# A change to a kernel

A Trainium2 kernel in raw Bass for eight cores. Each change is traced through the code before it is run; then its result is given, and at the end why.

## The inputs

From the reference program:

~~~python
D_MODEL = 1024
BATCH = 1
SEQ = 512
DEPTH = 1
D_MIX = D_MODEL
M_HEADS = 4
M_DH = D_MODEL // 8
M_WIDTH = M_HEADS * M_DH
CONV_W = 4
CHUNK = 64
A_HEADS = 8
A_DH = D_MODEL // 16
A_WIDTH = A_HEADS * A_DH
IDX_HEADS = 8
IDX_DH = 64
TOPK_MAX = 256
Q_BLOCK = 128
P_HEADS = 8
N_KEYS = 128
N_EXPERTS = N_KEYS * N_KEYS
P_DK = 128
P_TOPK = 16
P_TOK_BLOCK = 128
EPS = 1e-6
_COL_SIZES = (M_WIDTH, M_WIDTH, M_WIDTH, M_WIDTH, M_HEADS, M_HEADS,
              A_WIDTH, A_DH, A_DH, IDX_HEADS * IDX_DH, IDX_DH, IDX_HEADS)
D_IN = 4 * M_WIDTH + 2 * M_HEADS + A_WIDTH + 2 * A_DH + IDX_HEADS * IDX_DH + IDX_DH + IDX_HEADS
F_GATE_OFFSET = 4 * M_WIDTH + M_HEADS
kernel_name = "hymba_mlstm_dsa_peer_block"
_drawn_inputs = setup_inputs
def setup_inputs(seed: int = 0) -> dict:
    key = jax.random.key(seed)
    ks = jax.random.split(key, 20)
    f32 = jnp.float32
    D = D_MODEL
    nrm = lambda k, s: jax.random.normal(k, s, f32)
    x = nrm(ks[0], (BATCH, SEQ, D))
    c = nrm(ks[1], (BATCH, D))
    w_ada = nrm(ks[2], (DEPTH, D, 6 * D)) * (0.5 * D ** -0.5)
    b_ada = nrm(ks[3], (DEPTH, 6 * D)) * 0.02
    norm1_g = 1.0 + 0.02 * nrm(ks[4], (DEPTH, D))
    w_in = nrm(ks[5], (DEPTH, D, D_IN)) * D ** -0.5
    f_bias = jnp.linspace(3.0, 6.0, M_HEADS, dtype=f32)
    b_in = (0.02 * nrm(ks[6], (DEPTH, D_IN))).at[:, F_GATE_OFFSET:F_GATE_OFFSET + M_HEADS].add(f_bias)
    conv_qk = nrm(ks[7], (DEPTH, CONV_W, 2 * M_WIDTH)) * CONV_W ** -0.5
    out_norm_m = 1.0 + 0.02 * nrm(ks[8], (DEPTH, M_WIDTH))
    out_norm_a = 1.0 + 0.02 * nrm(ks[9], (DEPTH, A_WIDTH))
    w_out = nrm(ks[10], (DEPTH, D_MIX, D)) * D_MIX ** -0.5
    norm2_g = 1.0 + 0.02 * nrm(ks[11], (DEPTH, D))
    w_peer_q = nrm(ks[12], (DEPTH, D, P_HEADS * P_DK)) * D ** -0.5
    peer_sub_keys = nrm(ks[13], (DEPTH, P_HEADS, 2, N_KEYS, P_DK // 2)) * (P_DK // 2) ** -0.5
    peer_u = nrm(ks[14], (DEPTH, N_EXPERTS, D)) * D ** -0.5
    peer_v = nrm(ks[15], (DEPTH, N_EXPERTS, D)) * P_HEADS ** -0.5
    final_g = 1.0 + 0.02 * nrm(ks[16], (D,))
    return {"x": x, "c": c, "w_ada": w_ada, "b_ada": b_ada, "norm1_g": norm1_g,
            "w_in": w_in, "b_in": b_in, "conv_qk": conv_qk, "out_norm_m": out_norm_m,
            "out_norm_a": out_norm_a, "w_out": w_out, "norm2_g": norm2_g,
            "w_peer_q": w_peer_q, "peer_sub_keys": peer_sub_keys, "peer_u": peer_u,
            "peer_v": peer_v, "final_g": final_g}
def setup_inputs(seed=0):
    import zlib
    import numpy as np
    out = dict(_drawn_inputs(seed))
    spreads = {}
    factors = {'norm1_g': 4.634,
     'out_norm_m': 79.053,
     'out_norm_a': 49.317,
     'norm2_g': 25.204,
     'final_g': 26.175}
    for name, (base, spread) in spreads.items():
        noise = np.random.default_rng([zlib.crc32(name.encode()), seed]).standard_normal(out[name].shape)
        drawn = base * np.exp(spread * noise) if base else spread * noise
        out[name] = __import__('jax').numpy.asarray(drawn.astype(out[name].dtype))
    for name, factor in factors.items():
        out[name] = (out[name] * factor).astype(out[name].dtype)
    return out
~~~

## The kernel

This version passes the check below. Parts that the changes do not touch are left out, as marked.

~~~python
import concourse.bass as bass
from concourse import mybir
from contextlib import ExitStack
CORES = 8
D = 1024
T = 512
P = 128
KB = D // P
NT = T // P
OWN = T // CORES
OWN0 = T - OWN
CONV_W = 4
WIN0 = OWN0 - 4
WIN = T - WIN0
M_HEADS, M_DH = 4, 128
A_HEADS, A_DH = 8, 64
PAIRS = A_HEADS // 2
# ... lines 18 to 20 left out
NEG, TAKEN = -1e30, -3e30
# ... lines 22 to 27 left out
C_C, C_SC1, C_SH1, C_G1, C_SC2, C_SH2, C_N1, C_N2 = (8 * n for n in range(8))
C_QA, C_IA, C_MK, C_MISC, C_MQ, C_MO = 64, 72, 73, 77, 78, 82
C_CONVQ, C_CONVK = 86, 102
# ... lines 31 to 37 stand in the diff
    slot = (7, 8, 4, 5, 0, 1, 2, 3)[n - ADA_G1]
    return slot, slot if slot >= 7 else slot + ADA_SLOTS
# ... lines 40 to 46 stand in the diff
SLOTS = PAIRS * P_TOPK
APART = 2
WHOLE = SLOTS - APART
class Steps:
    def __init__(self, eng, sem):
        self.eng, self.sem, self.n = eng, sem, 0
    def did(self, ins):
        ins.then_inc(self.sem, 1)
        self.n += 1
# ... lines 56 to 58 left out
    def do(self, ins):
        self.did(ins)
        self.settle()
def build_layer(nc, x_in, cols_in, rows_in, ada_in, w_a, w_qo, w_v, g2_in, wout_in, wq_in, keys_in, experts, out):
    fp32, fp32r, u32 = mybir.dt.float32, mybir.dt.float32r, mybir.dt.uint32
    ALU, ACT, AX = mybir.AluOpType, mybir.ActivationFunctionType, mybir.AxisListType
    BASE = 16512
    def at(name, shape, offset, dt=fp32):
        size = 4
        for n in shape[1:]:
            size *= n
        assert BASE + offset + size <= 229344, (name, offset, size)
        return nc.alloc_sbuf_tensor_at(name, shape, dt, offset=BASE + offset)
# ... lines 72 to 80 left out
    decay = at("decay", [P, NT, M_HEADS, OWN], 10240)
# ... lines 82 to 89 left out
    wq = at("wq", [P, PAIRS, KB, 256], A1)
    ring_more = at("ring_more", [P, RING - BASE_RING, 2 * D], A1)
    ada_wide = at("ada_wide", [P, WIDE_SLOTS, D], A1 + 8192)
    A2 = A1 + 32768
    scaled = at("scaled", [P, 2, T], A2)
    row_src = at("row_src", [1, R_G2], A2 + 4096)
    ada_early = at("ada_early", [P, ADA_SLOTS - ADA_RING, D], A2 + 12288)
    wout = at("wout", [P, KB, D], A2)
# ... lines 98 to 105 stand in the diff
    hm = at("hm", [OWN, M_HEADS, M_DH], A3 + 14368)
    hm_sq = at("hm_sq", [OWN, M_HEADS, M_DH], A3 + 16416)
    proj = at("proj", [P, D // 2], A3 + 16416)
    cat = at("cat", [P, KB, OWN], A3 + 18464)
    x2_tok = at("x2_tok", [P, D // 2], A3)
    g2_bc = at("g2_bc", [P, D // 2], A3 + 4096)
# ... lines 112 to 114 left out
    A4 = A3 + 26624
# ... lines 116 to 128 left out
    score = at("score", [P, T], A4 + 31904)
# ... lines 130 to 133 left out
    wv_hi = at("wv_hi", [P, WV_SLOTS, T], A4 + 40224, fp32r)
# ... lines 135 to 145 left out
    x2_sq = at("x2_sq", [P, KB, OWN], A4 + 25728)
    x2_amp = at("x2_amp", [P, KB, OWN + 1], A4 + 20480)
# ... lines 148 to 154 stand in the diff
    def packer(start, end):
        free = [start]
        def small(name, shape, dt=fp32):
            n = 4
            for k in shape[1:]:
                n *= k
            n = (n + 31) // 32 * 32
            free[0] += n
            assert free[0] <= end, name
            return at(name, shape, free[0] - n, dt)
        return small
    small = packer(A4 + 50464, 229344 - BASE)
    cols = small("cols", [P, C_END])
    ident = small("ident", [P, P])
    half_sum = small("half_sum", [P, P])
    ones = small("ones", [P, P])
# ... lines 171 to 177 stand in the diff
    amp1 = small("amp1", [P, KB])
    sh1 = small("sh1", [P, KB])
    g1 = small("g1", [P, KB])
    amp2 = small("amp2", [P, KB])
    sh2 = small("sh2", [P, KB])
# ... lines 183 to 188 left out
    emm = small("emm", [OWN, M_HEADS])
    den = small("den", [OWN, M_HEADS])
    hrs = small("hrs", [OWN, M_HEADS])
    wcol = small("wcol", [P, NT, M_HEADS])
# ... lines 193 to 214 left out
    bank = [nc.alloc_psum_tensor(f"bank{i}", [P, 512], fp32) for i in range(8)]
# ... lines 216 to 222 left out
    ada_bank = bank[4]
# ... lines 224 to 229 left out
    with ctx:
        names = {}
        def S(name):
            if name not in names:
                names[name] = ctx.enter_context(nc.semaphore(name))
            return names[name]
        block = ctx.enter_context(nc.Block())
        def ring_full(eng, n):
            eng.wait_ge(S(f"ring_in{n % RING}"), 16 * (n // RING + 1))
# ... lines 239 to 241 left out
        def ada_chunk(n):
            slot = ada_slot(n)[0]
            return ada_raw[:, slot, :] if slot < ADA_RING else ada_early[:, slot - ADA_RING, :]
        def ada_block(m):
            if m < ADA_RING:
                return ada_raw[:, m, :]
            if m < ADA_RING + SIDE_SLOTS:
                return ada_side[:, m - ADA_RING, :]
            if m < ADA_RING + SIDE_SLOTS + WIDE_SLOTS:
                return ada_wide[:, m - ADA_RING - SIDE_SLOTS, :]
            return ada_side[:, m - ADA_RING - SIDE_SLOTS - WIDE_SLOTS, :]
        def block_sem(m):
            if m < ADA_RING + SIDE_SLOTS:
                return f"ada_in{m}"
            wide = m - ADA_RING - SIDE_SLOTS
            return f"ada_in{ADA_SLOTS - 1 + wide // 2}" if wide < WIDE_SLOTS else block_sem(ADA_RING + wide - WIDE_SLOTS)
        def block_round(m):
            if m < ADA_RING + SIDE_SLOTS:
                return ada_round({0: 20, 1: 21, 2: 22, 3: 23, 4: 18, 5: 19, 6: 15, 7: 16}[m]) + 1
            wide = m - ADA_RING - SIDE_SLOTS
            if wide >= WIDE_SLOTS:
                return block_round(ADA_RING + wide - WIDE_SLOTS) + 1
            return ada_round(17) + 1 if wide < 2 else 1
# ... lines 265 to 267 left out
        blocks = [4 * half + j for j in range(4) for half in range(2)]
        def ada_full(eng, n):
            eng.wait_ge(S(f"ada_in{ada_slot(n)[0]}"), 16 * ada_round(n))
        @block.sync
        def _(sp):
            for k in range(4):
                sp.dma_start(x[:, 2 * k:2 * k + 2, :], x_in[:, 2 * k:2 * k + 2, :]).then_inc(S(f"xq_in{k}"), 16)
            def ada_load(n):
                slot, before = ada_slot(n)
                if before is not None:
                    sp.wait_ge(S("ada_used"), before + 1)
                sp.dma_start(ada_chunk(n), ada_in[n]).then_inc(S(f"ada_in{slot}"), 16)
            def block_load(m):
                sp.dma_start(ada_block(m), ada_in[ADA_DVE + m]).then_inc(S(block_sem(m)), 16)
            def block_pair(m):
                wide = m - ADA_RING - SIDE_SLOTS
                sp.dma_start(ada_wide[:, wide:wide + 2, :], ada_in[ADA_DVE + m:ADA_DVE + m + 2].rearrange("n p d -> p n d")
                             ).then_inc(S(block_sem(m)), 16)
            def wa_load(kb):
                if kb >= WA_SLOTS:
                    sp.wait_ge(S("a_done"), kb - WA_SLOTS + 1)
                sp.dma_start(wa_raw[:, kb % WA_SLOTS, :], w_a[kb]).then_inc(S(f"wa_in{kb % WA_SLOTS}"), 16)
            def wqo_load(kb):
                if kb >= WQO_SLOTS:
# ... lines 292 to 300 stand in the diff
                    sp.wait_ge(S("h_own"), KB)
                    sp.wait_ge(S("ada_used"), ADA_G1 + 4)
                sp.dma_start(wout[:, 2 * k:2 * k + 2, :], wout_in[:, 2 * k:2 * k + 2, :]).then_inc(S("wout_in"), 16)
            for n in range(2):
                ada_load(n)
# ... lines 306 to 319 left out
            ada_load(14)
            wa_load(5)
            ada_load(15)
            wa_load(6)
            wa_load(7)
# ... lines 325 to 352 stand in the diff
                block_load(m)
            sp.wait_ge(S("v_done"), NT)
# ... lines 355 to 373 stand in the diff
            sp.wait_ge(S("proj_done"), 1)
            wg2_load(0)
            wg2_load(1)
            sp.wait_ge(S("proj_done"), 3)
            wg2_load(2)
            wg2_load(3)
            sp.dma_start(row_end[:, :], rows_in[:, R_G2:R_END]).then_inc(S("end_in"), 16)
            sp.wait_ge(S("out_ready"), 1)
            sp.dma_start(out, y_end[:, :]).then_inc(S("out_saved"), 16)
            sp.wait_ge(S("out_saved"), 16)
        @block.gpsimd
        def _(pool):
# ... lines 386 to 402 left out
            def conv_keys(c):
                pool.wait_ge(S("taps"), c + 1)
                for back in range(1, CONV_W):
                    acc = taps[:, c % 2, 0, back:]
                    ins = pool.tensor_tensor(acc, acc, taps[:, c % 2, back, 0:T - back], ALU.add)
                    if back < CONV_W - 1:
                        own.do(ins)
                ins.then_inc(S("conv_k"), 1)
            def conv_queries():
                pool.wait_ge(S("zq_ready"), 1)
                for back in range(CONV_W):
                    tap = cols[:, C_CONVQ + 4 * (CONV_W - 1 - back):C_CONVQ + 4 * (CONV_W - back)]
                    own.did(pool.tensor_tensor(qtap[:, back, :, :], zq[:, :, 4 - back:4 - back + OWN],
                                               tap.unsqueeze(2).broadcast_to([P, M_HEADS, OWN]), ALU.mult))
                for back in range(1, CONV_W):
                    own.settle()
                    ins = pool.tensor_tensor(qtap[:, 0, :, :], qtap[:, 0, :, :], qtap[:, back, :, :], ALU.add)
# ... lines 420 to 431 stand in the diff
            pool.affine_select(out=decay[:, NT - 1, :, :], in_=decay[:, NT - 1, :, :], compare_op=ALU.is_ge, fill=0.0,
                               base=OWN, pattern=[[0, M_HEADS], [1, OWN]], channel_multiplier=-1
                               ).then_inc(S("decay_cut"), 1)
            for n in range(WHOLE):
                pair, k = divmod(n, P_TOPK)
# ... lines 437 to 442 left out
                if n >= RING:
                    pool.wait_ge(S("added"), n - RING + 1)
                elif n == BASE_RING:
                    pool.wait_ge(S("keys_dot"), 2)
                elif n > BASE_RING:
                    pool.wait_ge(S("q_dot"), n - BASE_RING + 1)
                pool.indirect_dma_start(out=ring_slot(n), out_offset=None, in_=experts,
                                        in_offset=bass.IndirectOffsetOnAxis(ap=expert[:, pair, k:k + 1], axis=0)
                                        ).then_inc(S(f"ring_in{n % RING}"), 16)
            for half in range(2):
                for n in range(WHOLE, SLOTS):
                    if half == 0:
                        pool.wait_ge(S("added"), n - RING + 1)
# ... lines 456 to 461 left out
        def _(act):
# ... lines 463 to 465 left out
            act.dma_start(cols[:, :], cols_in).then_inc(S("cols_in"), 16)
# ... lines 467 to 479 left out
            def wa_high(kb):
                act.wait_ge(S(f"wa_in{kb % WA_SLOTS}"), 16 * (kb // WA_SLOTS + 1))
                if kb >= 2:
                    act.wait_ge(S("a_done"), kb - 1)
                A(wa_hi[:, kb % 2, :], wa_raw[:, kb % WA_SLOTS, IA:], ACT.Copy).then_inc(S("wa_high"), 1)
            act.wait_ge(S("row_bc"), 4)
# ... lines 486 to 495 stand in the diff
                A(h_own[:, kb, :], scaled[:, kb % 2, WIN0:], ACT.Identity, bias=sh1[:, kb:kb + 1]
                  ).then_inc(S("h_own"), 1)
                wa_high(kb)
            def idx_relu(p):
                act.wait_ge(S("idx_dot"), p + 1)
                if p >= 2:
                    act.wait_ge(S("idx_added"), p - 1)
                A(relu[:, p % 2, :], idx_bank[p % 2][:, :], ACT.Relu).then_inc(S("idx_relu"), 1)
            def conv_taps(c):
                act.wait_ge(S("zk_masked"), 1)
                if c >= 2:
                    act.wait_ge(S("conv_k"), c - 1)
                    act.wait_ge(S("k_ready"), c - 1)
# ... lines 509 to 512 left out
            def conv_silu(c):
                act.wait_ge(S("conv_k"), c + 1)
                A(zk[:, c, :], taps[:, c % 2, 0, :], ACT.Silu).then_inc(S("k_ready"), 1)
            act.wait_ge(S("qa_done"), 1)
            A(qa_tok[:, :], bank[0][:, :], ACT.Copy).then_inc(S("tok_out"), 1)
            value_high(0)
            act.wait_ge(S("qa_done"), 2)
            A(ia[:, :], bank[1][:, :], ACT.Identity, bias=cols[:, C_IA:C_IA + 1]).then_inc(S("a_out"), 1)
            act.wait_ge(S("qa_done"), 3)
            A(zmisc[:, :], bank[6][:, :], ACT.Identity, bias=cols[:, C_MISC:C_MISC + 1]).then_inc(S("a_out"), 1)
            def keys_out(c):
                A(zk[:, c, :], k_bank[c][:, :], ACT.Identity, bias=cols[:, C_MK + c:C_MK + c + 1]).then_inc(S("zk_ready"), 1)
# ... lines 525 to 531 stand in the diff
            keys_out(0)
            idx_relu(2)
            idx_relu(3)
# ... lines 535 to 548 stand in the diff
            conv_taps(2)
            value_high(5)
            conv_silu(1)
# ... lines 552 to 558 stand in the diff
            act.wait_ge(S("col_tr"), 1)
            A(wcol[:, :, :], gate_bank[:, 0:16].rearrange("p (j h) -> p j h", j=NT), ACT.Copy).then_inc(S("wcol"), 1)
            A(emm[:, :], gate_bank[0:OWN, 16:20], ACT.Copy).then_inc(S("wcol"), 1)
            act.wait_ge(S("tok_tr"), 2)
# ... lines 563 to 578 stand in the diff
                  accum_out=s_sum[:, p:p + 1]).then_inc(S("p_ready"), 1)
# ... lines 580 to 593 left out
            for b in range(2):
                act.wait_ge(S("num_dot"), b + 1)
                A(num[:, 2 * b:2 * b + 2, :], num_bank[b][0:OWN, 0:2 * (M_DH + 1)].rearrange("p (h e) -> p h e", h=2),
                  ACT.Copy).then_inc(S("num_out"), 1)
# ... lines 598 to 600 left out
            act.wait_ge(S("heads_mean"), 1)
# ... lines 602 to 609 stand in the diff
                act.wait_ge(S("x2_ready"), k + 1)
                A(x2_sq[:, k, :], x2[:, blocks[k], :], ACT.Square).then_inc(S("x2_sq"), 1)
            act.wait_ge(S("sq_sum"), 2)
            A(rstd2[:, :], sum_bank[:, 0:OWN], ACT.Sqrt, scale=1.0 / D, bias=eps[:, :]).then_inc(S("root"), 1)
# ... lines 614 to 639 left out
            A(silu_rep[:, :, :], silu_c[:, :].unsqueeze(2).broadcast_to([P, KB, OWN]), ACT.Copy).then_inc(S("c_rep"), 1)
# ... lines 641 to 646 left out
            for n in range(SLOTS):
# ... lines 648 to 661 left out
                A(diag[:, n % 2, :], half_sum[:, 0:OWN], ACT.Copy, scale=coef[:, n:n + 1]).then_inc(S("diag"), 1)
# ... lines 663 to 667 left out
            A(y_rs[:, :], sum_bank[:, 0:1], ACT.Sqrt, scale=1.0 / D, bias=eps[:, :]).then_inc(S("root"), 1)
        @block.vector
        def _(dve):
# ... lines 671 to 674 left out
            def inverse_root(n, ms, rs):
                V.tensor_scalar(rs, ms, 1.0 / D, EPS, ALU.mult, ALU.add).then_inc(S("mean"), 1)
# ... lines 677 to 684 stand in the diff
                n = 2 * kb
                if kb > 1:
                    ada_sum(n)
                if kb > 0:
                    ada_sum(n + 1)
                dve.wait_ge(S("ada_used"), n + 2)
# ... lines 691 to 699 left out
            dve.wait_ge(S("xq_in0"), 16)
# ... lines 701 to 703 left out
            V.tensor_tensor(x_sq[:, 2, :], x_sq[:, 0, :], x_sq[:, 2, :], ALU.add).then_inc(S("x_sq_dve"), 1)
# ... lines 705 to 709 left out
            V.tensor_tensor(x_sq[:, 6, :], x_sq[:, 6, :], x_sq[:, 7, :], ALU.add).then_inc(S("x_sq_dve"), 1)
# ... lines 711 to 722 left out
            for kb in range(KB):
# ... lines 724 to 737 left out
                V.tensor_tensor(wa_lo[:, kb % 2, :], wa_raw[:, kb % WA_SLOTS, IA:], wa_hi[:, kb % 2, :].bitcast(fp32),
                                ALU.subtract).then_inc(S("wa_low"), 1)
# ... lines 740 to 750 left out
            V.tensor_tensor(qa[:, :, :], bank[0][:, :].rearrange("p (h t) -> p h t", h=A_HEADS),
                            cols[:, C_QA:C_QA + A_HEADS].unsqueeze(2).broadcast_to([P, A_HEADS, OWN]), ALU.add
                            ).then_inc(S("qa_ready"), 1)
            dve.wait_ge(S("misc"), 1)
# ... lines 755 to 760 stand in the diff
                w = idx_w[:, p:p + 1]
                if p == 0:
                    ins = V.tensor_scalar(score[:, :], relu[:, 0, :], w, None, ALU.mult)
                else:
                    dve.wait_ge(S("idx_added"), p)
                    ins = V.scalar_tensor_tensor(out=score[:, :], in0=relu[:, p % 2, :], scalar=w, in1=score[:, :],
# ... lines 767 to 774 stand in the diff
                ins = V.tensor_tensor(edge(zk[:, c, :]), edge(zk[:, c, :]), edge(valid[:, :]), ALU.mult)
                own.did(ins)
# ... lines 777 to 781 left out
            dve.sem_inc(S("score_ready"), 1)
            def best_keys(turns):
                rounds = 4
                with dve.Fori(0, turns):
                    for r in range(rounds):
                        V.max(best8[:, :], score[:, :]).then_inc(rnd, 1)
                        dve.wait_ge(rnd, 2 * r + 1)
                        V.match_replace(score[:, :], best8[:, :], score[:, :], TAKEN).then_inc(rnd, 1)
                        dve.wait_ge(rnd, 2 * r + 2)
# ... lines 791 to 803 stand in the diff
            own.did(V.tensor_tensor(rows[:, ROW_W, 0:OWN0], rows[:, ROW_W, 0:OWN0], causal[0:4, 0:OWN0], ALU.add))
            dve.wait_ge(S("pool_filled"), 1)
            own.do(V.tensor_tensor_scan(out=R(ROW_B), data0=valid_before[0:4, :], data1=R(ROW_L), initial=0.0, op0=ALU.mult,
                                        op1=ALU.add))
            own.do(V.tensor_tensor(R(ROW_W), R(ROW_W), R(ROW_B), ALU.subtract))
            own.do(V.tensor_tensor_scan(out=R(ROW_MX), data0=R(ROW_W), data1=R(ROW_W), initial=0.0, op0=ALU.max,
                                        op1=ALU.max))
# ... lines 811 to 834 stand in the diff
                own.do(V.tensor_tensor_reduce(out=prob[:, p, :], in0=logit_bank[p % 2][:, :], in1=score[:, :], scale=1.0,
# ... lines 836 to 846 stand in the diff
                V.scalar_tensor_tensor(out=sdec[:, 2 * b:2 * b + 2, :, :].rearrange("p j h t -> p (j h t)"),
# ... lines 848 to 853 stand in the diff
            dve.wait_ge(S("mo_ready"), M_HEADS)
            four_tiles = [P, 4, OWN]
            own.do(V.tensor_tensor(mo[:, :, :], mo[:, :, :], cols[:, C_OUTM:C_OUTM + 4].unsqueeze(2).broadcast_to(four_tiles),
# ... lines 857 to 864 left out
            dve.wait_ge(S("emm"), 1)
# ... lines 866 to 869 left out
            V.scalar_tensor_tensor(out=hrs[:, :], in0=hrs[:, :], scalar=1.0 / M_DH, in1=den[:, :], op0=ALU.mult,
                                   op1=ALU.add).then_inc(S("heads_mean"), 1)
            dve.wait_ge(S("p_ready"), PAIRS)
            three = [P, PAIRS, A_DH]
            own.did(V.scalar_tensor_tensor(out=s_sum[:, :], in0=s_sum[:, :], scalar=EPS, in1=s_sum[:, :], op0=ALU.mult,
                                           op1=ALU.mult))
            heads = [OWN, M_HEADS, M_DH]
            dve.wait_ge(S("heads_root"), 1)
# ... lines 878 to 887 stand in the diff
            own.do(V.tensor_tensor(att_sq[:, :, :], att[:, :, :], att[:, :, :], ALU.mult))
            own.do(V.reduce_sum(o_rs[:, :], att_sq[:, :, :], AX.X))
            V.scalar_tensor_tensor(out=o_rs[:, :], in0=o_rs[:, :], scalar=1.0 / A_DH, in1=s_sum[:, :], op0=ALU.mult,
                                   op1=ALU.add).then_inc(S("heads_mean"), 1)
            dve.wait_ge(S("heads_root"), 2)
            own.do(V.reciprocal(o_rs[:, :], o_rs[:, :]))
            V.tensor_tensor(att[:, :, :], att[:, :, :], o_rs[:, :].unsqueeze(2).broadcast_to(three), ALU.mult
                            ).then_inc(S("att_ready"), 1)
# ... lines 896 to 910 stand in the diff
                                          op0=ALU.add, op1=ALU.mult))
# ... lines 912 to 915 left out
            for b in range(2):
                dve.wait_ge(S("proj_tr"), b + 1)
                for n in blocks[4 * b:4 * b + 4]:
                    c = n % 2 * P + n // 4 * OWN
                    V.scalar_tensor_tensor(out=x2[:, n, :], in0=turn_bank[b][:, c:c + OWN], scalar=g1[:, n:n + 1],
                                           in1=x_own[:, n, :], op0=ALU.mult, op1=ALU.add).then_inc(S("x2_ready"), 1)
# ... lines 922 to 928 left out
            def peer_input(b):
# ... lines 930 to 932 left out
                V.tensor_tensor(h2d[:, k, :, :], x2_normed[:, k, :].unsqueeze(2).broadcast_to(doubled),
                                sh2[:, k].unsqueeze(2).unsqueeze(3).broadcast_to(doubled), ALU.add).then_inc(S("h2_ready"), 1)
# ... lines 935 to 1013 left out
            def expert_dots(p, first, end):
                for n in range(p * P_TOPK + first, p * P_TOPK + end):
# ... lines 1016 to 1018 left out
                    V.tensor_tensor_reduce(out=dot_junk[:, n % 2, :], in0=ring_slot(n)[:, 0:D], in1=h2_tok[:, :],
                                           scale=1.0, scalar=0.0, op0=ALU.mult, op1=ALU.add,
# ... lines 1021 to 1032 left out
            for k, c in enumerate(quarters):
                dve.wait_ge(S("y_done"), k + 1)
                own.do(V.tensor_tensor(y_end[:, c], y_bank[k][:, 0:D // 4], g2_bc[:, c], ALU.mult))
                V.tensor_tensor(y_end[:, c], y_end[:, c], x2_tok[:, c], ALU.add).then_inc(S("y_end"), 1)
# ... lines 1037 to 1041 left out
        def _(pe):
            mm, tr = nc.tensor.matmul, nc.tensor.transpose
# ... lines 1044 to 1049 left out
            def row(b, r):
                mm(bank[b][:, :], ones[0:1, :], row_src[0:1, r:r + 512], start=True, stop=True).then_inc(S("row_bc"), 1)
# ... lines 1052 to 1058 left out
            pe.wait_ge(S("xq_in0"), 16)
# ... lines 1060 to 1077 left out
            for kb in range(KB):
# ... lines 1079 to 1081 left out
                pe.wait_ge(S(f"wa_in{kb % WA_SLOTS}"), 16 * (kb // WA_SLOTS + 1))
# ... lines 1083 to 1101 left out
            def own_queries(kb):
                pe.wait_ge(S(f"wqo_in{kb % WQO_SLOTS}"), 16 * (kb // WQO_SLOTS + 1))
# ... lines 1104 to 1112 left out
            def turn_gates():
                pe.wait_ge(S("tok_out"), 2)
                for j in range(2):
                    ins = tr(mo_bank[:, (2 + j) * P:(3 + j) * P], mo_tok[:, j * P:(j + 1) * P], ident[:, :])
                ins.then_inc(S("tok_tr"), 1)
            def value_product(kb):
                pe.wait_ge(S("wv_low"), kb + 1)
# ... lines 1120 to 1143 left out
            pe.wait_ge(S("qa_ready"), 1)
# ... lines 1145 to 1154 left out
            pe.wait_ge(S("idx_added"), PAIRS)
            mm(bank[0][:, :], half_sum[:, :], score[:, :], start=True, stop=True).then_inc(S("idx_sum"), 1)
# ... lines 1157 to 1161 left out
            def gate_columns():
                pe.wait_ge(S("rows_ready"), 1)
                pe.wait_ge(S("idx_relu"), PAIRS)
                for j in range(NT):
                    tr(gate_bank[:, 4 * j:4 * j + 4], rows[:, ROW_W, j * P:(j + 1) * P], ident[0:4, 0:4])
                tr(gate_bank[0:OWN, 16:20], rows[:, ROW_B, OWN0:], ident[0:4, 0:4])
                for h in range(M_HEADS):
                    ins = mm(gate_bank[:, 256 + h * OWN:256 + (h + 1) * OWN], ident[0:4, h:h + 1].broadcast_to([4, P]),
                             rows[:, ROW_MX, OWN0:], start=True, stop=True)
                ins.then_inc(S("col_tr"), 1)
            def logits(p):
                if p == 0:
                    pe.wait_ge(S("score_ready"), 1)
                elif p == 1:
                    pe.wait_ge(S("decay_arg"), 1)
                else:
                    pe.wait_ge(S("s_masked"), p - 1)
                mm(logit_bank[p % 2][:, :], qa[64:128, 2 * p:2 * p + 2, :].rearrange("p h t -> p (h t)"), ia[64:128, :],
                   start=True, stop=True).then_inc(S("logits"), 1)
# ... lines 1181 to 1192 left out
            def keys_with_queries():
                pe.wait_ge(S("k_ready"), M_HEADS)
# ... lines 1195 to 1206 left out
            def project(first, end, k):
                for kb in range(first, end):
                    for half in range(2):
                        w = wout[:, kb, half * D // 2:(half + 1) * D // 2]
                        ins = mm(proj_bank[k][below(half), 0:D // 4], cat[:, kb, :], w[:, quarters[k]], start=(kb == 0),
                                 stop=(kb == KB - 1), skip_group_check=True)
# ... lines 1213 to 1226 stand in the diff
            value_product(1)
            def own_product(kb):
# ... lines 1229 to 1233 left out
            own_product(5)
            value_product(3)
# ... lines 1236 to 1249 stand in the diff
            prob_tr(1)
            logits(3)
# ... lines 1252 to 1254 left out
            for b in range(2):
                for h in (2 * b, 2 * b + 1):
                    c = (h % 2) * (M_DH + 1)
                    for j in range(NT):
                        ins = mm(num_bank[b][0:OWN, c:c + M_DH + 1], sdec[:, j, h, :], v_aug[:, j, h, :], start=(j == 0),
                                 stop=(j == NT - 1))
                ins.then_inc(S("num_dot"), 1)
            values(0)
# ... lines 1263 to 1277 stand in the diff
            pe.wait_ge(S("att_ready"), 1)
            for a in range(2):
                ins = tr(att_bank[:, a * P:(a + 1) * P], att[:, 2 * a:2 * a + 2, :].rearrange("p a d -> p (a d)"), ident[:, :])
# ... lines 1281 to 1289 stand in the diff
                project(4, KB, k).then_inc(S("proj_done"), 1)
            for k in range(2):
                pe.wait_ge(S("proj_out"), k + 1)
                for j in range(2):
                    ins = tr(turn_bank[k][:, j * P:(j + 1) * P], proj[:, (2 * k + j) * P:(2 * k + j + 1) * P], ident[:, :])
# ... lines 1295 to 1310 left out
            pe.wait_ge(S("xq_in0"), 32)
# ... lines 1312 to 1388 left out
def lay_out(inputs):
# ... lines 1390 to 1403 left out
    w_ada, b_ada = a["w_ada"][0], a["b_ada"][0]
# ... lines 1405 to 1408 left out
    cols = np.concatenate([
# ... lines 1410 to 1415 left out
    row = lambda valid: np.concatenate([a["c"].reshape(-1), valid, b_in[0, mv], b_ada[5 * D:], a["final_g"]])[None, :]
    blocks = w_ada.T.reshape(-1, P, D)
    w_out = a["w_out"][0]
    w_out = np.concatenate([w_out[0:512], w_out[512:][order]], axis=0)
    by_rows = lambda w: w.reshape(KB, P, -1).transpose(1, 0, 2)
# ... lines 1421 to 1427 stand in the diff
        "g2": by_rows(w_ada[:, 5 * D:]),
        "wout": by_rows(w_out),
        "wq": a["w_peer_q"][0].reshape(KB, P, PAIRS, 256).transpose(2, 1, 0, 3),
# ... lines 1431 to 1436 left out
    for core in range(CORES):
# ... lines 1438 to 1441 left out
        own = {"x": np.ascontiguousarray(x.reshape(T, KB, P).transpose(2, 1, 0)), "rows": np.ascontiguousarray(row(valid))}
# ... lines 1443 to 1456 left out
~~~

## The check

Each version is built for the chip and then run in the instruction-level simulator with its race detector on. The run must end, and the outputs must be finite and agree with the reference within bounds. A version can fail by a data race, a semaphore race, a deadlock, NaN or inf, wrong values, a read of memory that it has not written, or a refusal by the build. The simulator fills memory that was never written with NaN and refuses most reads of bytes that still belong to an earlier tile.

## Change 1, to the kernel above

~~~diff
--- before.py
+++ after.py
@@ -31,7 +31,7 @@
 C_OUTM, C_OUTA, C_POS, C_END = 118, 122, 126, 127
 R_C, R_VALID, R_MV, R_G2, R_FG, R_END = 0, 1024, 1536, 2048, 3072, 4096
 ADA_RING, ADA_SLOTS, ADA_G1, ADA_DVE, ADA_ALL = 4, 9, 2 * KB, 3 * KB, 5 * KB
-SIDE_SLOTS, WIDE_SLOTS, ADA_BLOCKS = 4, 6, 2 * KB
+SIDE_SLOTS, WIDE_SLOTS = 4, 6
 def ada_slot(n):
     if n < ADA_G1:
         return n % ADA_SLOTS, n - ADA_SLOTS if n >= ADA_SLOTS else None
@@ -40,7 +40,7 @@
 def ada_round(n):
     before = ada_slot(n)[1]
     return 1 if before is None else ada_round(before) + 1
-WA_SLOTS, WQO_SLOTS, WV_SLOTS, RING, BASE_RING = 3, 3, 3, 12, 8
+WA_SLOTS, WQO_SLOTS, WV_SLOTS, WV_RAW, RING, BASE_RING = 3, 3, 3, 4, 12, 8
 G2_SLOT = 12
 G2_STEP = G2_SLOT + 3
 ROUTE_SLOT = 5
@@ -98,8 +98,8 @@
     wg2 = at("wg2", [P, KB, D], A2)
     A3 = A2 + 32768
     wqo_raw = at("wqo_raw", [P, WQO_SLOTS, WQO], A3)
-    wv_raw = at("wv_raw", [P, WV_SLOTS, T], A3 + 12288)
-    wv_lo = at("wv_lo", [P, WV_SLOTS, T], A3 + 18432, fp32r)
+    wv_raw = at("wv_raw", [P, WV_RAW, T], A3 + 12288)
+    wv_lo = at("wv_lo", [P, WV_SLOTS, T], A3 + 20480, fp32r)
     qtap = at("qtap", [P, CONV_W, M_HEADS, OWN], A3)
     prob_t = at("prob_t", [P, 2, NT, P], A3 + 4096)
     num = at("num", [OWN, M_HEADS, M_DH + 1], A3 + 12288)
@@ -148,7 +148,7 @@
     x2_normed = at("x2_normed", [P, KB, OWN], A4 + 25728)
     rstd2 = at("rstd2", [P, OWN], A4 + 27776)
     row_end = at("row_end", [1, R_END - R_G2], A4 + 29856)
-    ada_row = at("ada_row", [P, 2, 2 * P], A4 + 36000)
+    ada_row = at("ada_row", [P, 2 * P], A4 + 36000)
     att = at("att", [P, PAIRS, A_DH], A4 + 33952)
     att_sq = at("att_sq", [P, PAIRS, A_DH], A4 + 34976)
     diag = at("diag", [P, 2, OWN], A4 + 38048)
@@ -171,7 +171,7 @@
     iota = small("iota", [P, OWN])
     silu_c = small("silu_c", [P, KB])
     sc1_bias = small("sc1_bias", [P, KB])
-    ada_acc = small("ada_acc", [P, ADA_DVE])
+    ada_acc = small("ada_acc", [P, ADA_DVE + KB])
     rstd = small("rstd", [P, NT])
     eps = small("eps", [P, 1])
     warm = small("warm", [P, 1])
@@ -292,9 +292,9 @@
                     sp.wait_ge(S("qo_done"), kb - WQO_SLOTS + 1)
                 sp.dma_start(wqo_raw[:, kb % WQO_SLOTS, :], w_qo[kb]).then_inc(S(f"wqo_in{kb % WQO_SLOTS}"), 16)
             def wv_load(kb):
-                if kb >= WV_SLOTS:
-                    sp.wait_ge(S("wv_low"), kb - WV_SLOTS + 1)
-                sp.dma_start(wv_raw[:, kb % WV_SLOTS, :], w_v[kb]).then_inc(S(f"wv_in{kb % WV_SLOTS}"), 16)
+                if kb >= WV_RAW:
+                    sp.wait_ge(S("wv_low"), kb - WV_RAW + 1)
+                sp.dma_start(wv_raw[:, kb % WV_RAW, :], w_v[kb]).then_inc(S(f"wv_in{kb % WV_RAW}"), 16)
             def wout_load(k):
                 if k == 0:
                     sp.wait_ge(S("h_low"), KB)
@@ -325,28 +325,29 @@
             ada_load(16)
             ada_load(17)
             wv_load(0)
+            wv_load(1)
             wqo_load(0)
-            wv_load(1)
             ada_load(18)
-            wv_load(2)
             wqo_load(1)
             ada_load(19)
+            wv_load(2)
             wqo_load(2)
-            for n in range(20, 23):
-                ada_load(n)
             wv_load(3)
+            ada_load(20)
+            ada_load(21)
             wqo_load(3)
             wv_load(4)
+            wout_load(0)
             wqo_load(4)
             wqo_load(5)
-            wout_load(0)
             wv_load(5)
             wout_load(1)
             wqo_load(6)
-            ada_load(23)
             wv_load(6)
             wqo_load(7)
             wv_load(7)
+            ada_load(22)
+            ada_load(23)
             wout_load(2)
             wout_load(3)
             for m in range(4, 8):
@@ -355,19 +356,19 @@
             block_pair(8)
             block_pair(10)
             block_pair(12)
+            sp.dma_start(wq[:, 0, :, :], wq_in[0]).then_inc(S("xq_in0"), 16)
+            for m in range(4):
+                sp.wait_ge(S("ada_used"), ADA_G1 + 5 + m)
+                block_load(m)
             for m in (14, 15):
                 sp.wait_ge(S("ada_mm"), m - 13)
                 block_load(m)
-            for m in range(4):
-                sp.wait_ge(S("ada_used"), ADA_G1 + 5 + m)
-                block_load(m)
-            sp.dma_start(wq[:, 0, :, :], wq_in[0]).then_inc(S("xq_in0"), 16)
             for side in range(2):
                 sp.dma_start(keys[64 * side:64 * side + 64, :, :], keys_in[side]).then_inc(S("keys_in"), 16)
             sp.wait_ge(S("k_ready"), M_HEADS)
             sp.dma_start(x_own[:, :, :], x_in[:, :, OWN0:]).then_inc(S("x_own_in"), 16)
             for p in range(1, PAIRS):
-                sp.wait_ge(S("ada_mm"), SIDE_SLOTS + 2 * p)
+                sp.wait_ge(S("ada_used"), ADA_DVE + 2 * p)
                 sp.dma_start(wq[:, p, :, :], wq_in[p]).then_inc(S(f"xq_in{p}"), 16)
             def wg2_load(k):
                 sp.dma_start(wg2[:, 2 * k:2 * k + 2, :], g2_in[:, 2 * k:2 * k + 2, :]).then_inc(S("end_in"), 16)
@@ -420,12 +421,20 @@
                     if back < CONV_W - 1:
                         own.did(ins)
                 ins.then_inc(S("conv_q"), 1)
-            pool.wait_ge(S("idx_added"), PAIRS)
-            for kb in range(WV_SLOTS):
+            def value_low(kb):
                 pool.wait_ge(S("wv_high"), kb + 1)
-                pool.tensor_tensor(wv_lo[:, kb, :], wv_raw[:, kb, :], wv_hi[:, kb, :].bitcast(fp32), ALU.subtract
-                                   ).then_inc(S("wv_low"), 1)
-            for c in range(M_HEADS):
+                pool.tensor_tensor(wv_lo[:, kb % WV_SLOTS, :], wv_raw[:, kb % WV_RAW, :],
+                                   wv_hi[:, kb % WV_SLOTS, :].bitcast(fp32), ALU.subtract).then_inc(S("wv_low"), 1)
+            pool.wait_ge(S("qa_ready"), 1)
+            value_low(0)
+            value_low(1)
+            pool.wait_ge(S("score_ready"), 1)
+            value_low(2)
+            conv_keys(0)
+            value_low(3)
+            value_low(4)
+            pool.wait_ge(S("rows_ready"), 1)
+            for c in range(1, M_HEADS):
                 conv_keys(c)
             conv_queries()
             pool.wait_ge(S("decay_exp"), 1)
@@ -486,10 +495,10 @@
             A(valid[:, :], bank[3][:, :], ACT.Copy).then_inc(S("row_out"), 1)
             A(mv_bias[:, :], bank[4][:, :], ACT.Copy).then_inc(S("row_out"), 1)
             def value_high(kb):
-                act.wait_ge(S(f"wv_in{kb % WV_SLOTS}"), 16 * (kb // WV_SLOTS + 1))
+                act.wait_ge(S(f"wv_in{kb % WV_RAW}"), 16 * (kb // WV_RAW + 1))
                 if kb >= WV_SLOTS:
                     act.wait_ge(S("v_used"), kb - WV_SLOTS + 1)
-                A(wv_hi[:, kb % WV_SLOTS, :], wv_raw[:, kb % WV_SLOTS, :], ACT.Copy).then_inc(S("wv_high"), 1)
+                A(wv_hi[:, kb % WV_SLOTS, :], wv_raw[:, kb % WV_RAW, :], ACT.Copy).then_inc(S("wv_high"), 1)
             for kb in range(KB):
                 act.wait_ge(S("h_scaled"), kb + 1)
                 A(hs_hi[:, kb, :], scaled[:, kb % 2, :], ACT.Identity, bias=sh1[:, kb:kb + 1]).then_inc(S("h_high"), 1)
@@ -525,7 +534,6 @@
             value_high(1)
             act.wait_ge(S("misc_tr"), 1)
             A(misc[:, :, :], bank[6][:, :].rearrange("p (j e) -> p j e", j=NT), ACT.Copy).then_inc(S("misc"), 1)
-            value_high(2)
             idx_relu(0)
             idx_relu(1)
             act.wait_ge(S("qa_done"), 4)
@@ -535,14 +543,15 @@
             act.wait_ge(S("a_done"), KB)
             for c in range(1, M_HEADS):
                 keys_out(c)
+            value_high(2)
             conv_taps(0)
             own.did(A(rows[:, ROW_W, :], zmisc[MI:MI + 4, :], ACT.Copy))
             own.did(A(rows[:, ROW_L, :], zmisc[MF:MF + 4, :], ACT.Copy))
             own.settle()
             own.do(A(rows[:, ROW_MX, :], rows[:, ROW_L, :], ACT.Abs))
-            value_high(3)
             own.do(A(rows[:, ROW_MX, :], rows[:, ROW_MX, :], ACT.Exp, scale=-1.0))
             A(rows[:, ROW_MX, :], rows[:, ROW_MX, :], ACT.Ln, bias=1.0).then_inc(S("soft_f"), 1)
+            value_high(3)
             value_high(4)
             conv_taps(1)
             conv_silu(0)
@@ -552,7 +561,6 @@
             value_high(6)
             conv_taps(3)
             conv_silu(2)
-            conv_silu(3)
             value_high(7)
             act.wait_ge(S("qo_done"), KB)
             A(mo_tok[:, :], mo_bank[:, 0:2 * P], ACT.Copy).then_inc(S("tok_out"), 1)
@@ -563,16 +571,17 @@
             for c in range(M_HEADS):
                 ins = A(mo[:, c, :], mo_turned(c), ACT.Sigmoid, bias=cols[:, C_MO + c:C_MO + c + 1])
                 ins.then_inc(S("mo_ready"), 1)
+            conv_silu(3)
             act.wait_ge(S("conv_q"), 1)
             A(qc[:, :, :], qtap[:, 0, :, :], ACT.Silu).then_inc(S("q_ready"), 1)
+            act.wait_ge(S("decay_arg"), 1)
+            A(decay[:, :, :, :], decay[:, :, :, :], ACT.Exp).then_inc(S("decay_exp"), 1)
+            act.wait_ge(S("wcol"), 2)
+            A(emm[:, :], emm[:, :], ACT.Exp, scale=-1.0).then_inc(S("emm"), 1)
             for j in range(NT):
                 act.wait_ge(S("v_done"), j + 1)
                 A(v_aug[:, j, :, 0:M_DH], mv_bank[j][:, :].rearrange("p (h d) -> p h d", h=M_HEADS), ACT.Copy
                   ).then_inc(S("mv_out"), 1)
-            act.wait_ge(S("decay_arg"), 1)
-            A(decay[:, :, :, :], decay[:, :, :, :], ACT.Exp).then_inc(S("decay_exp"), 1)
-            act.wait_ge(S("wcol"), 2)
-            A(emm[:, :], emm[:, :], ACT.Exp, scale=-1.0).then_inc(S("emm"), 1)
             def att_exp(p):
                 act.wait_ge(S("s_masked"), p + 1)
                 A(prob[:, p, :], prob[:, p, :], ACT.Exp, bias=s_neg[:, p:p + 1], scale=A_DH ** -0.5,
@@ -602,8 +611,8 @@
             A(hrs[:, :], hrs[:, :], ACT.Sqrt).then_inc(S("heads_root"), 1)
             prob_out(2)
             prob_out(3)
-            act.wait_ge(S("ada_mm"), 2 * KB)
-            A(ada_row[:, :, :], ada_bank[:, :].rearrange("p (v c) -> p v c", v=2), ACT.Copy).then_inc(S("ada_row"), 1)
+            act.wait_ge(S("ada_mm"), KB)
+            A(ada_row[:, :], ada_bank[:, 0:2 * P], ACT.Copy).then_inc(S("ada_row"), 1)
             act.wait_ge(S("heads_mean"), 2)
             A(o_rs[:, :], o_rs[:, :], ACT.Sqrt).then_inc(S("heads_root"), 1)
             for k in range(KB):
@@ -677,8 +686,13 @@
                 dve.wait_ge(S("root"), n + 1)
                 own.do(V.reciprocal(rs, rs))
             def ada_sum(n):
-                ada_full(dve, n)
-                chunk = ada_chunk(n)
+                if n < ADA_DVE:
+                    ada_full(dve, n)
+                    chunk = ada_chunk(n)
+                else:
+                    m = n - ADA_DVE + KB
+                    dve.wait_ge(S(block_sem(m)), 16 * block_round(m))
+                    chunk = ada_block(m)
                 V.tensor_tensor_reduce(out=chunk, in0=chunk, in1=silu_bc[:, :], scale=1.0, scalar=0.0, op0=ALU.mult,
                                        op1=ALU.add, accum_out=ada_acc[:, n:n + 1]).then_inc(S("ada_used"), 1)
             def shift_and_scale(kb):
@@ -755,6 +769,7 @@
             for half in range(2):
                 w = misc[OWN:P, NT - 1, IW:IW + 8].rearrange("p (a b) -> p a b", b=2)[:, :, half]
                 own.did(V.tensor_copy(idx_w[half * OWN:(half + 1) * OWN, :], w))
+            ada_sum(18)
             own.settle()
             for p in range(PAIRS):
                 dve.wait_ge(S("idx_relu"), p + 1)
@@ -767,8 +782,7 @@
                                                  op0=ALU.mult, op1=ALU.add)
                 ins.then_inc(S("idx_added"), 1)
                 if p == 1:
-                    ada_sum(18)
-            ada_sum(19)
+                    ada_sum(19)
             dve.wait_ge(S("zk_ready"), M_HEADS)
             edge = lambda a: a.rearrange("p (n t) -> p n t", t=OWN)[:, 0:T // OWN - 1, OWN - CONV_W:]
             for c in range(M_HEADS):
@@ -791,13 +805,10 @@
                     dve.sem_clear(rnd)
             def value_low(kb):
                 dve.wait_ge(S("wv_high"), kb + 1)
-                V.tensor_tensor(wv_lo[:, kb % WV_SLOTS, :], wv_raw[:, kb % WV_SLOTS, :],
+                dve.wait_ge(S("wv_low"), kb)
+                V.tensor_tensor(wv_lo[:, kb % WV_SLOTS, :], wv_raw[:, kb % WV_RAW, :],
                                 wv_hi[:, kb % WV_SLOTS, :].bitcast(fp32), ALU.subtract).then_inc(S("wv_low"), 1)
-            best_keys(1)
-            dve.wait_ge(S("wv_low"), WV_SLOTS)
-            value_low(3)
-            best_keys(1)
-            value_low(4)
+            best_keys(2)
             dve.wait_ge(S("soft_f"), 1)
             own.do(V.scalar_tensor_tensor(out=R(ROW_L), in0=R(ROW_L), scalar=0.0, in1=R(ROW_MX), op0=ALU.min,
                                           op1=ALU.subtract))
@@ -811,24 +822,24 @@
             own.do(V.tensor_tensor(rows[:, ROW_B, OWN0:], rows[:, ROW_B, OWN0:], rows[:, ROW_MX, OWN0:], ALU.add))
             dve.sem_inc(S("rows_ready"), 1)
             value_low(5)
+            best_keys(1)
             value_low(6)
-            best_keys(1)
+            value_low(7)
             dve.wait_ge(S("qo_done"), KB)
             own.do(V.tensor_tensor(zq[:, :, :], mq_bank[:, 0:M_HEADS * WIN].rearrange("p (c t) -> p c t", c=M_HEADS),
                                    cols[:, C_MQ:C_MQ + M_HEADS].unsqueeze(2).broadcast_to([P, M_HEADS, WIN]), ALU.add))
             before = zq[:, :, 0:WIN - OWN]
             V.tensor_tensor(before, before, valid[:, WIN0:OWN0].unsqueeze(1).broadcast_to([P, M_HEADS, WIN - OWN]), ALU.mult
                             ).then_inc(S("zq_ready"), 1)
-            value_low(7)
-            best_keys(1)
-            own.do(V.tensor_scalar(score[:, :], score[:, :], (NEG + TAKEN) / 2, NEG, ALU.is_gt, ALU.mult))
             dve.wait_ge(S("wcol"), 2)
-            dve.wait_ge(S("k_ready"), M_HEADS)
+            dve.wait_ge(S("k_ready"), M_HEADS - 1)
             four = [P, NT, M_HEADS, OWN]
             own.do(V.tensor_tensor(decay[:, :, :, :], wcol[:, :, :].unsqueeze(3).broadcast_to(four),
                                    gate_bank[:, 256:].rearrange("p (h t) -> p h t", h=M_HEADS).unsqueeze(1).broadcast_to(four),
                                    ALU.subtract))
             V.tensor_scalar(decay[:, :, :, :], decay[:, :, :, :], 0.0, None, ALU.min).then_inc(S("decay_arg"), 1)
+            best_keys(1)
+            own.do(V.tensor_scalar(score[:, :], score[:, :], (NEG + TAKEN) / 2, NEG, ALU.is_gt, ALU.mult))
             own.do(V.tensor_tensor(score[:, :], score[:, :], causal[:, :], ALU.add))
             def masked(p):
                 dve.wait_ge(S("logits"), p + 1)
@@ -836,11 +847,10 @@
                                               scalar=-3.0e38, op0=ALU.add, op1=ALU.max, accum_out=s_max[:, p:p + 1]))
                 V.tensor_scalar(s_neg[:, p:p + 1], s_max[:, p:p + 1], -A_DH ** -0.5, None, ALU.mult
                                 ).then_inc(S("s_masked"), 1)
+            dve.wait_ge(S("k_ready"), M_HEADS)
             masked(0)
             masked(1)
             masked(2)
-            ada_sum(20)
-            ada_sum(21)
             dve.wait_ge(S("decay_cut"), 1)
             for b in range(2):
                 dve.wait_ge(S("qk_dot"), b + 1)
@@ -848,6 +858,8 @@
                                        in0=dot_bank[b][:, :], scalar=W_SCALE,
                                        in1=decay[:, 2 * b:2 * b + 2, :, :].rearrange("p j h t -> p (j h t)"),
                                        op0=ALU.mult, op1=ALU.mult).then_inc(S("decayed"), 1)
+            ada_sum(20)
+            ada_sum(21)
             masked(3)
             ada_sum(22)
             ada_sum(23)
@@ -878,10 +890,12 @@
             own.do(V.reciprocal(hrs[:, :], hrs[:, :]))
             V.tensor_tensor(hm[:, :, :], num[:, :, 0:M_DH], hrs[:, :].unsqueeze(2).broadcast_to(heads), ALU.mult
                             ).then_inc(S("hm_ready"), 1)
+            ada_sum(24)
             doubled = [P, 4, 2, OWN]
             by_tile = lambda b: b[:, 0:256].rearrange("p (a t) -> p a t", a=4)
             dve.wait_ge(S("hm_tr"), 1)
             V.tensor_tensor(cat[:, 0:4, :], by_tile(hm_bank), mo[:, :, :], ALU.mult).then_inc(S("cat"), 1)
+            ada_sum(25)
             dve.wait_ge(S("o_dot"), PAIRS)
             heads_o = value_bank[:, 0:PAIRS * A_DH].rearrange("p (a d) -> p a d", a=PAIRS)
             own.do(V.tensor_copy(att[:, :, :], heads_o))
@@ -896,15 +910,15 @@
             dve.wait_ge(S("att_tr"), 1)
             V.tensor_tensor(cat[:, 4:8, :], by_tile(att_bank),
                             cols[:, C_OUTA:C_OUTA + 4].unsqueeze(2).broadcast_to(four_tiles), ALU.mult).then_inc(S("cat"), 1)
-            dve.wait_ge(S("ada_used"), ADA_DVE)
+            for n in range(26, 32):
+                ada_sum(n)
+            dve.wait_ge(S("ada_used"), ADA_DVE + KB)
             own.did(V.tensor_tensor(g1[:, :], ada_acc[:, ADA_G1:ADA_DVE], cols[:, C_G1:C_G1 + KB], ALU.add))
-            def ada_column(dst, v, c):
-                turned = ada_bank[:, 2 * v * P:(2 * v + 2) * P].rearrange("p (a g q) -> p g a q", a=2, q=32)[:, :, :, 0]
-                column = lambda t: t.rearrange("p (g a) -> p g a", a=2)
-                own.did(V.tensor_tensor(column(dst), turned, column(cols[:, c:c + KB]), ALU.add))
+            own.did(V.tensor_tensor(sh2[:, :], ada_acc[:, ADA_DVE:], cols[:, C_SH2:C_SH2 + KB], ALU.add))
             dve.wait_ge(S("ada_turn"), 1)
-            ada_column(amp2[:, :], 0, C_SC2)
-            ada_column(sh2[:, :], 1, C_SH2)
+            turned = ada_bank[:, 0:2 * P].rearrange("p (a g q) -> p g a q", a=2, q=32)[:, :, :, 0]
+            column = lambda t: t.rearrange("p (g a) -> p g a", a=2)
+            own.did(V.tensor_tensor(column(amp2[:, :]), turned, column(cols[:, C_SC2:C_SC2 + KB]), ALU.add))
             own.settle()
             own.did(V.tensor_copy(x2_amp[:, :, OWN], sh2[:, :]))
             own.do(V.scalar_tensor_tensor(out=amp2[:, :], in0=amp2[:, :], scalar=1.0, in1=cols[:, C_N2:C_N2 + KB],
@@ -1213,14 +1227,13 @@
                 return ins
             def ada_product(first, end):
                 for k in range(first, end):
-                    m = (k + ADA_RING) % ADA_BLOCKS
+                    m = (k + ADA_RING) % KB
                     if k == 0:
                         pe.wait_ge(S("mv_out"), 3)
                     pe.wait_ge(S(block_sem(m)), 16 * block_round(m))
-                    v, kb = divmod(m, KB)
                     for g in range(4):
-                        ins = mm(ada_bank[32 * g:32 * g + 32, v * 256:(v + 1) * 256], silu_c[:, kb:kb + 1].broadcast_to([P, 32]),
-                                 ada_block(m)[:, g * 256:(g + 1) * 256], start=(k == 0), stop=(k == ADA_BLOCKS - 1),
+                        ins = mm(ada_bank[32 * g:32 * g + 32, 0:256], silu_c[:, m:m + 1].broadcast_to([P, 32]),
+                                 ada_block(m)[:, g * 256:(g + 1) * 256], start=(k == 0), stop=(k == KB - 1),
                                  skip_group_check=True)
                     ins.then_inc(S("ada_mm"), 1)
             value_product(0)
@@ -1236,14 +1249,14 @@
             own_product(6)
             value_product(4)
             own_product(7)
+            gate_columns()
             value_product(5)
-            gate_columns()
+            turn_gates()
             value_product(6)
-            turn_gates()
             logits(0)
             value_product(7)
+            logits(1)
             keys_with_queries()
-            logits(1)
             logits(2)
             ada_product(0, 4)
             prob_tr(0)
@@ -1263,15 +1276,13 @@
             prob_tr(2)
             values(1)
             prob_tr(3)
-            ada_product(4, 8)
-            ada_product(8, 12)
             pe.wait_ge(S("hm_ready"), 1)
             for h in range(M_HEADS):
                 ins = tr(hm_bank[:, h * OWN:(h + 1) * OWN], hm[:, h, :], ident[0:OWN, 0:OWN])
             ins.then_inc(S("hm_tr"), 1)
             values(2)
             values(3)
-            ada_product(12, 16)
+            ada_product(4, 8)
             pe.wait_ge(S("wout_in"), 64)
             pe.wait_ge(S("cat"), 1)
             project(0, 4, 0)
@@ -1281,9 +1292,8 @@
             ins.then_inc(S("att_tr"), 1)
             project(0, 4, 1).then_inc(S("proj_done"), 1)
             pe.wait_ge(S("ada_row"), 1)
-            for v in range(2):
-                for a in range(2):
-                    ins = tr(ada_bank[:, (2 * v + a) * P:(2 * v + a + 1) * P], ada_row[:, v, a * P:(a + 1) * P], ident[:, :])
+            for a in range(2):
+                ins = tr(ada_bank[:, a * P:(a + 1) * P], ada_row[:, a * P:(a + 1) * P], ident[:, :])
             ins.then_inc(S("ada_turn"), 1)
             pe.wait_ge(S("cat"), 2)
             for k in range(2):
@@ -1421,7 +1431,7 @@
     shared = {
         "cols": cols,
         "ada": np.concatenate([np.stack([blocks[n] for kb in range(KB) for n in (KB + kb, kb)]), blocks[2 * KB:3 * KB],
-                               w_ada[:, 4 * D:5 * D].reshape(KB, P, D), w_ada[:, 3 * D:4 * D].reshape(KB, P, D)]),
+                               w_ada[:, 4 * D:5 * D].reshape(KB, P, D), blocks[3 * KB:4 * KB]]),
         "w_a": first(w_in).reshape(KB, P, WA),
         "w_qo": np.concatenate([w_in[:, mq], w_in[:, mo]], axis=1).reshape(KB, P, WQO),
         "w_v": w_in[:, mv].reshape(KB, P, T),
~~~

### Trace

1. Hunks in order.
   - Constants: `ADA_BLOCKS` removed, `WV_RAW = 4` added.
   - SBUF: `wv_raw` has 4 slots, `wv_lo` moves to A3+20480, `ada_row` is halved, `ada_acc` has 32 columns.
   - Sync queue: `wv_load` uses modulus 4 and semaphores `wv_in0..3`. The loads are reordered, `wq[0]` goes before blocks 0..3, blocks 14 and 15 follow those, and `wq[p]` waits on `ada_used`.
   - Pool: `value_low(0..4)`, new waits `qa_ready`, `score_ready`, `rows_ready`.
   - Scalar: `value_high(2)`, `value_high(3)`, `conv_silu(3)` and the `v_aug` copies move, and `ada_row` waits `ada_mm` 8.
   - Vector: `ada_sum` reaches n=31, `best_keys` is 2+1+1 turns, the decay argument moves earlier behind `k_ready` 3, and sh2 comes from `ada_acc`.
   - Tensor: 8 ada products, `gate_columns`, `turn_gates`, `logits(1)` earlier.
   - Host: blocks 8..15 of the second half become transposed rows.

2. Space. `wv_raw` covers A3+12288 to +20480 (4 × 2048). `wv_lo` covers +20480 to +26624 (3 × 2048), and A4 = A3+26624, so the two meet exactly and end exactly. `ada_row` ends at A4+37024. `ada_acc` grows from 96 to 128 bytes; the packer total has left-out members and cannot be formed, and the growth is 32 bytes.

3. Do the raw slots recycle safely? `wv_load(4)` writes raw[0] and waits `wv_low` 1, so `value_low(0)` has read it. `wv_load(5)` waits 2, and `wv_load(7)` writes raw[3] and waits 4. The reader waits `16 * (kb // WV_RAW + 1)`: kb 3 waits 16 on `wv_in3`, kb 4 waits 32 on `wv_in0`, kb 7 waits 32 on `wv_in3`. All match.

4. Does `value_low(3)` overwrite wv_lo[0] under the matmul? It waits `wv_high` 4. The fourth `value_high` waited `v_used` 1, which is product 0. The same chain holds at kb 7, through `v_used` 5. Two engines now increment `wv_low`, Pool five times and Vector three. The added `dve.wait_ge(S("wv_low"), kb)` makes the sixth increment follow the fifth, so no wait can be met by a different increment.

5. Sync queue before `v_done`. `wout_load(0)` waits `ada_used` 20, and now stands before `wqo_load(4)`. Could the Tensor engine need wqo 4 before the index dots that let Vector reach `ada_sum(19)`? In the version before, `wqo_load(3)` stood behind `wv_load(3)`, which waited `wv_low` 1, and Pool waited `idx_added` 4 for that. Since that version ends, every index dot precedes own query 3. No cycle. `ada_load(19)` itself precedes `wout_load(0)`, and count 20 means n=16..19 are summed, so the `ada_early` slots under `wout` are free.

6. Pool chain. `value_low(0)` and `(1)` need two highs, which Scalar issues before the index relus. `value_low(2)` needs `value_high(2)`, after `keys_out`. `conv_keys(0)` needs `conv_taps(0)`, which needs `zk_masked`; Vector issues those masks before `score_ready`. `value_low(3)` and `(4)` need `v_used` 1 and 2, and products 0 and 1 need `wv_low` 1 and 2. Then `rows_ready` needs `soft_f`, which follows `conv_taps(0)` only. `pool_filled` is incremented in left-out lines.

7. Last values. Tensor runs products 3 and 4 (`wv_low` 4, 5), own 7, then `gate_columns` on `rows_ready`. Vector `value_low(5)` needs `value_high(5)`, behind `conv_silu(0)` and `conv_taps(2)`: met by `conv_keys(0)`. `value_high(6)` sits in left-out lines by context; it needs `v_used` 4. `value_high(7)` follows `conv_silu(2)`, which needs `conv_keys(2)`, free after `rows_ready`, and `v_used` 5. Scalar then gives `tok_out` 2, so `turn_gates` ends, and products 6 and 7 have their lows. This closes.

8. Attention start. `logits(1)` now precedes `keys_with_queries` and waits `decay_arg`. Vector gives it after `zq_ready`, `wcol` 2 and `k_ready` 3; none of the three needs `logits(1)`. `masked(0)` waits `k_ready` 4, which is `conv_silu(3)` after the sigmoids; those need `tok_tr` 2 from `turn_gates`. `logits(2)` needs `s_masked` 1. No cycle.

9. Is the weaker `k_ready` 3 enough for `decay` at 10240? Chunks 0 and 2 use taps slot 0, and 1 and 3 use slot 1. If `decay` lies in slot 0, count 3 releases it; if it touches slot 1, chunk 3 races. The address of `taps` is left out. The restored `k_ready` 4 wait stands in front of `prob` writes. Open, with no printed fault.

10. PSUM banks. `gate_bank` is read by Scalar before `wcol` 2, and Vector reads it only after. The `decay_arg` wait keeps the next logits off that read, if they share a bank; the alias lines are left out. Skill page "PSUM — Partial Sum Buffer" says that `first_mm` clears per bank and quadrant; each g writes its own 32 partitions, so four starts at k=0 do not clear one another.

11. Ada products. k=0..7 gives m = 4,5,6,7,0,1,2,3, with `silu_c` column m, and host blocks 24+m are scale rows m. `ada_mm` ends at 8, as Scalar waits. `ada_turn` follows two transposes, and the view `a g q` reads columns 0:256. Output 256g+128a+p lands in amp2 column 2g+a, as before.

12. Shift sums. n=24..31 gives m=8..15, the host's `blocks[3 * KB:4 * KB]`, so `ada_acc[p, 24+k]` is output 128k+p of the shift, which is what sh2 needs. Semaphores: m=8 waits 48 on `ada_in8` (loads 8, 17, pair). m=14 waits 80 on `ada_in4` (4, 13, 18, block 4, block 14). Block 14 is issued after `ada_mm` 1, which read block 4. All three counts match.

13. `wq[1]` covers blocks 8 and 9; it waits `ada_used` 26, so n=25 is done. `wq[3]` waits 30, covering n=29, m=13. `wq[0]` lies below `ada_wide` and now depends on `v_done` alone among the late waits; the names of older tiles at A1 are left out, though `block_pair(8)` already enters A1 under this wait.

14. Does `silu_bc` survive until n=31? Its reads formerly ended at n=23, before `keys` and `x_own` loads. Its address and theirs are left out, so an overlap is possible and cannot be shown.

15. Tail deadlock. `ada_product(4, 8)` needs blocks 0..3, thus `ada_used` 21..24. Vector sums 20..23 need only `qk_dot`, `decay_cut` and `logits` 4, all earlier on Tensor. Sums 26..31 follow `att_tr`; nothing before that waits on them. `blocks` 4..7 load after `wv_low` 4 instead of 5, into `ada_side`, whose address is left out; count 4 still implies `score_ready` and `value_high(3)`, now placed after the reads of `zmisc`.

16. Turns sum to 2+1+1 = 4, as 1+1+1+1 did, and the final `is_gt` still follows the last.

17. Weighing. Every printed semaphore count, slot and mapping closes. The residual risks are hidden aliases: `silu_bc`, `taps` under `decay`, and `ada_side`. The riskiest new access that can be judged is the `wq[p]` load over `ada_wide`, closed by `sp.wait_ge(S("ada_used"), ADA_DVE + 2 * p)`. The forecast is a pass, with a data race as the likeliest alternative.

Verdict before the run: it passes the check (chance of passing: 73 in 100).

### Result

The version passed the check. It also gave the right result on a Trainium2 chip.

## Why change 1 passed

A near version failed with a data race:

~~~text
RaceCondition: Single-core race (core 0)
WRITE(prob_60) without proper synchronization with prior op READ(taps_55) which is Activation instruction #88, but this WRITE is only synchronized with Activation instructions through #83.
Prior Instruction I-811 : ACT Activation wait:S[conv_k]>=4 out=[dt.float32@zk_92_set+1536:[[2048, 128], [1, 512]]] in=[dt.float32@taps_55_set+2048:[[4096, 128], [1, 512]], 0, 1, 0] func=ActivationFunctionType.Silu  update:S[k_ready]++1
[cut]
~~~

From that version to this one:

~~~diff
--- before.py
+++ after.py
@@ -848,4 +848,5 @@
                 V.tensor_scalar(s_neg[:, p:p + 1], s_max[:, p:p + 1], -A_DH ** -0.5, None, ALU.mult
                                 ).then_inc(S("s_masked"), 1)
+            dve.wait_ge(S("k_ready"), M_HEADS)
             masked(0)
             masked(1)
~~~

The easiest break is the weakened wait before the decay argument. `dve.wait_ge(S("k_ready"), M_HEADS)` became `M_HEADS - 1`, and Scalar now issues `conv_silu(3)` after the four sigmoids. That Silu reads `taps[:, 1, 0, :]`, since 3 % 2 = 1. `masked(0)` writes `prob[:, 0, :]` on Vector. The placement of `taps` and `prob` is not printed, but the message pairs a write of `prob_60` with a read of `taps_55`, so their bytes overlap.

The added `dve.wait_ge(S("k_ready"), M_HEADS)` directly before `masked(0)` holds the write until the fourth Silu has completed. The near version lacks only that line. Its message names Activation instruction #88, which waits `S[conv_k]>=4` and reads at `taps_55_set+2048`, the start of slot 1, while the write is ordered only through #83. The earlier wait for count 3 covers chunks 0 to 2 and not this read.

In the kernel before the change, the wait for count 4 stood before the decay argument and so before every `prob` write. The rule comes from the message and the code: a write over aliased bytes must wait for the last reader on the other engine.

The trace in hindsight. The forecast was right. Step 9 came nearest to the cause: it saw that count 3 leaves chunk 3 open and that the count 4 wait stands "in front of `prob` writes", but named no overlap of `prob` with `taps`. Step 17 instead ranked the `wq[p]` load riskiest; its counts 26, 28 and 30 do hold.

Step 12 holds: the waits of 48 for m=8 and 80 for m=14, and the `ada_mm` count of 1 before block 14 is loaded, are all right.

Step 7 is wrong that `value_high(6)` sits in left-out lines: the diff prints it as context, just before `conv_taps(3)`; its count, `v_used` 4, is right. Step 15 is wrong that `decay_cut` comes from Tensor: Pool increments it, after Scalar's `decay_exp`, which needs only `decay_arg` from Vector, so the conclusion that there is no cycle stands. Steps 9, 13, 14 and 15 rested on left-out addresses. The result settles their doubts: the detector found no race of `decay` with chunk 3, none on `silu_bc` up to n=31, and none from the earlier loads into `ada_side`.

To carry over. When a semaphore wait is lowered by one and the last producer is moved later on its queue, list every later write that the old wait protected, including writes to buffers that alias the producer's input. Check that the full count is awaited before the first of them that overlaps what the moved producer reads or writes.
